# A change to a kernel

A Trainium2 kernel in Tile. Each change is traced through the code before it is run; then its result is given, and at the end why.

## The inputs

From the reference program:

~~~python
D_MODEL = 1024
BATCH = 1
SEQ = 512
DEPTH = 2
EXPAND = 2
D_MIX = EXPAND * D_MODEL
D_CONV = D_MIX // 2
D_RET = D_MIX - D_CONV
CONV_GROUPS = 8
CONV_K = 3
RET_HEADS = 8
RET_HEAD_DIM = D_RET // RET_HEADS
CHUNK = 128
ROPE_BASE = 10000.0
NORM_EPS = 1e-6
IN_COLS = 4 * D_CONV + 4 * D_RET
N_META = 16
EPS = 1e-6
SSD_D_INNER = 2 * D_MODEL
SSD_HEAD_DIM = 64
SSD_HEADS = SSD_D_INNER // SSD_HEAD_DIM
SSD_GROUPS = 8
SSD_HPG = SSD_HEADS // SSD_GROUPS
SSD_STATE = 128
SSD_CONV = 4
SSD_CHUNK = 128
SSD_CONV_DIM = SSD_D_INNER + 2 * SSD_GROUPS * SSD_STATE
SSD_IN_DIM = SSD_D_INNER + SSD_CONV_DIM + SSD_HEADS
MLA_HEADS = 16
MLA_NOPE = 64
MLA_ROPE = 32
MLA_V = 64
MLA_QK = MLA_NOPE + MLA_ROPE
MLA_Q_RANK = 384
MLA_KV_RANK = 256
MLA_IN_DIM = MLA_Q_RANK + MLA_KV_RANK + MLA_ROPE
ROPE_THETA = 10000.0
ATTN_BLOCK = 128
D_FF = 4 * D_MODEL
N_SSD_LAYERS = (DEPTH + 1) // 2
N_MLA_LAYERS = DEPTH // 2
_drawn_inputs = setup_inputs
def setup_inputs(seed=0):
    out = dict(first_inputs(seed))
    for name, value in second_inputs(seed + 1).items():
        if name != "x":
            out[name + "_2"] = value
    return out
def setup_inputs(seed=0):
    import zlib
    import numpy as np
    out = dict(_drawn_inputs(seed))
    spreads = {}
    factors = {'ln_mix_2': 3.541,
     'ln_mlp_2': 3.41,
     'ssd_conv_b_2': 3.505,
     'ssd_norm_2': 5.149,
     'mla_q_a_norm_2': 8.0,
     'mla_kv_a_norm_2': 8.0,
     'mla_q_norm_2': 8.0,
     'mla_k_norm_2': 8.0,
     'ssd_d_2': 4.262}
    for name, (base, spread) in spreads.items():
        noise = np.random.default_rng([zlib.crc32(name.encode()), seed]).standard_normal(out[name].shape)
        drawn = base * np.exp(spread * noise) if base else spread * noise
        out[name] = __import__('jax').numpy.asarray(drawn.astype(out[name].dtype))
    for name, factor in factors.items():
        out[name] = (out[name] * factor).astype(out[name].dtype)
    return out
~~~

## The kernel

This version passes the check below. Parts that the changes do not touch are left out, as marked.

~~~python
import math
from contextlib import ExitStack
import numpy as np
import concourse.bass as bass
import concourse.tile as tile
from concourse import mybir
F32 = mybir.dt.float32
F32R = mybir.dt.float32r
I32 = mybir.dt.int32
BF16 = mybir.dt.bfloat16
AF = mybir.ActivationFunctionType
ALU = mybir.AluOpType
PSUM = bass.MemoryType.PSUM
P = 128
D = 1024
SEQ = 512
META = 16
T2 = SEQ + META
HW = T2 // 2
EPS = 1e-6
RET_HEADS = 8
CAST = 2
# ... lines 23 to 25 left out
class Stream:
# ... lines 27 to 29 left out
        self.plan = []
        self.done = []
        self.pos = 0
    def add(self, key, loads, kt, cols, perm=None, rcols=None, eng=None):
        self.plan.append((key, loads, kt, cols, perm, rcols or cols, eng or self.nc.vector))
    def emit(self, i):
        if i < len(self.done):
            return
        nc = self.nc
        key, loads, kt, cols, perm, rcols, eng = self.plan[i]
        hi = self.pool.tile([P, 2048], F32R, tag="whi", name=f"whi{i}", bufs=2)
        lo = self.pool.tile([P, 2048], F32R, tag="wlo", name=f"wlo{i}", bufs=2)
        raw = self.pool.tile([P, 2048], F32, tag="wraw", name=f"wraw{i}", bufs=2)
# ... lines 43 to 65 stand in the diff
        while len(self.done) <= min(i + 1, len(self.plan) - 1):
            self.emit(len(self.done))
        self.pos += 1
        r = self.done[i]
        self.done[i] = None
        return r
def build(ctx, tc, a, stop=None):
    nc = tc.nc
    V = nc.vector
    out = a["out"]
    cp = ctx.enter_context(tc.tile_pool(name="cp", bufs=1))
    wp = ctx.enter_context(tc.tile_pool(name="wp", bufs=2))
# ... lines 78 to 80 left out
    ws = Stream(tc, wp)
    for l in range(2):
        w_in, w_out = a["w_in"][l], a["w_out"][l]
        for p in range(4):
            for nm, b0 in (("c", 1024), ("x", 2048), ("b", 0), ("z", 3072)):
                c0 = b0 + 256 * p
# ... lines 87 to 89 left out
        for p in range(4):
            for nm, b0 in (("q", 4096), ("k", 5120), ("v", 6144), ("rz", 7168)):
                c0 = b0 + 256 * p
                ws.add((l, nm, p), [(0, w_in[:, c0 : c0 + 256])], 8, 256)
        for q in range(4):
            ws.add((l, "ob", q), [(0, w_out[1024:, 256 * q : 256 * q + 256])], 8, 256)
    sw_in, sw_out = a["ssd_w_in_2"][0], a["ssd_w_out_2"][0]
# ... lines 97 to 103 stand in the diff
        if g == 4:
            for q in range(4):
                ws.add(("so", 0, q), [(0, sw_out[:1024, 256 * q : 256 * q + 256])], 8, 256)
    for q in range(4):
        ws.add(("so", 1, q), [(0, sw_out[1024:1792, 256 * q : 256 * q + 256])], 6, 256)
    ws.add(("so", 2, 0), [(0, sw_out[1792:])], 2, 1024)
    def plan_mlp(i):
        up, dn = a["mlp_w_up_2"][i], a["mlp_w_down_2"][i]
        for f in range(4):
            for q in range(4):
                c0 = 1024 * f + 256 * q
# ... lines 115 to 118 left out
    mw_in, mw_q, mw_kv, mw_out = (a[n][0] for n in ("mla_w_in_2", "mla_w_q_b_2", "mla_w_kv_b_2", "mla_w_out_2"))
    for q in range(2):
        ws.add(("mi", q), [(0, mw_in[:, 256 * q : 256 * q + 256])], 8, 256)
    def perm_i(d, r):
        hv = [(d[:, :, 0:128], r[:, :, 0:128])]
# ... lines 124 to 128 left out
    def perm_q(d, r):
# ... lines 130 to 135 left out
        return [(d[:, :, 256 * i : 256 * i + 256].rearrange("p k (h c) -> p k h c", h=4),
                 r[:, :, :, 64 * i : 64 * i + 64]) for i in range(2)]
# ... lines 138 to 146 stand in the diff
    pairs = pair_ctx.enter_context(tc.tile_pool(name="pairs", bufs=1, space=PSUM))
    PB = [pairs.tile([P, 2, 512], F32, name=f"pb{i}") for i in range(2)]
    BANK = [PB[i // 2][:, i % 2] for i in range(4)] + side
    turn = [0, 0]
    def acc():
        turn[0] += 1
        return BANK[(turn[0] - 1) % 4]
    def acc2():
        turn[1] += 1
        return PB[(turn[1] - 1) % 2]
    ident = cp.tile([P, P], F32, name="ident")
    nc.scalar.dma_start(ident, a["c_ident"])
    ones = cp.tile([P, P], F32, name="ones")
# ... lines 160 to 162 left out
    tri = cp.tile([P, P], F32, name="tri")
    cols = cp.tile([P, 4], F32, name="cols")
    Rx = cp.tile([P, T2], F32, name="Rx")
    vec = cp.tile([P, 3 * P], F32, name="vec")
    xres = cp.tile([P, 8, T2], F32, name="xres")
    V_PRE, V_POST, V_CW, V_LNM, V_LNF = 0, 16, 32, 80, 96
    V_SCW, V_SCB, V_SNG, V_QA, V_KVA = 128, 256, 288, 304, 307
    class Operand:
        def __init__(self, name):
            self.t = [[xp.tile([P, 4, T2], F32R, tag=f"x{q}{i}", name=f"x{q}{i}_{name}") for i in range(2)]
                      for q in "hl"]
        def __call__(self, q, k, cs):
            return self.t[q][k // 4][:, k % 4, cs]
    def gcol(base, i):
        return vec[:, base + i : base + i + 1]
    def prep(X, k, cs, g, src=None):
        src = xres[:, k, cs] if src is None else src
        nc.scalar.activation(X(0, k, cs), src, AF.Identity, scale=g)
        V.scalar_tensor_tensor(X(1, k, cs), src, g, X(0, k, cs).bitcast(F32), ALU.mult, ALU.subtract)
    def mm3(outs, w, wsl, x, nk):
        for k in range(nk):
            for wq, xq in ((0, 0), (0, 1), (1, 0)):
                for ps, cs in outs:
                    nc.tensor.matmul(ps, w[wq][:, k, wsl], x(xq, k, cs), start=(k == 0 and wq + xq == 0),
                                     stop=(k == nk - 1 and wq == 1))
# ... lines 188 to 192 left out
    def mixop(mix):
        return lambda q, k, cs: mix[k][q][:, cs]
    def rsqrt_small(y, m, t):
        V.tensor_scalar(y.bitcast(I32), m.bitcast(I32), -0.5, 1597463007.0, ALU.mult, ALU.add)
        for _ in range(3):
# ... lines 198 to 204 left out
    def split(dst, src, cs, eng=V):
# ... lines 206 to 208 left out
    def sq_acc(mk, dst, k, src, name):
        if k == 0:
            nc.scalar.activation(dst, src, AF.Square)
        else:
            v = mk(name)[:, : src.shape[-1]]
            nc.scalar.activation(v, src, AF.Square)
            nc.gpsimd.tensor_tensor(dst, dst, v, ALU.add)
    def rstd(dst, sums, n, bank):
        ps = bank[:, : sums.shape[-1]]
        nc.tensor.matmul(ps, ones, sums, start=True, stop=True)
        rsqrt_mean(dst, ps, n)
    def rsqrt_mean(dst, ps, n):
        nc.scalar.activation(dst, ps, AF.Sqrt, bias=eps, scale=1.0 / n)
        V.reciprocal(dst, dst)
    def halves(t):
        return t.rearrange("p (h c) -> p h c", h=2)
    CS = QS = slice(META, T2)
    HS = (slice(0, HW), slice(HW, T2))
    PARTS = ((0, 256), (256, 512))
    FULL = ((0, 512),)
    MS = slice(0, SEQ)
# ... lines 230 to 241 stand in the diff
        sums = bp.tile([P, SEQ], F32, name="sums1")
        oS = bp.tile([P, 8, SEQ], F32, name="oS")
        rot = tc.dram_tile([2, P, SEQ], F32, name="rot")
        xraw = oS.rearrange("p k s -> p (k s)").rearrange("p (b d) -> p b d", b=4)
# ... lines 246 to 278 stand in the diff
                    ("ssd_conv_w_2", "o t (k p) -> (o t k) p", 128, 0), ("ssd_conv_b_2", "o (k p) -> (o k) p", 32, 1),
                    ("ssd_norm_2", "o (k p) -> (o k) p", 16, 1), ("mla_q_a_norm_2", "o (k p) -> (o k) p", 3, 1),
                    ("mla_kv_a_norm_2", "o (k p) -> (o k) p", 2, 1)):
# ... lines 282 to 287 stand in the diff
            mt = bp.tile([P, 4, 256], F32, tag="v", name="mt", bufs=2).rearrange("p a b -> p (a b)")
            nc.sync.dma_start(mt[:META], a["meta_tokens_2"])
            for k in range(8):
                nc.tensor.transpose(D1[:, META * k : META * k + META],
                                    mt[:META, P * k : P * k + P], ident[:META, :META])
            V.tensor_copy(xres[:, :, :META], D1[:, : 8 * META].rearrange("p (k t) -> p k t", k=8))
            msq = tmp("msq")
            V.tensor_tensor(msq[:, : 8 * META].rearrange("p (k t) -> p k t", k=8), xres[:, :, :META],
                            xres[:, :, :META], ALU.mult)
            V.tensor_reduce(msq[:, 256 : 256 + META], msq[:, : 8 * META].rearrange("p (k t) -> p t k", k=8),
# ... lines 298 to 304 stand in the diff
            V.tensor_scalar(ang, ang, cols[:, 0:1], None, ALU.mult)
            m12 = oS[:, 2]
# ... lines 307 to 309 left out
            m22 = oS[:, 3]
# ... lines 311 to 315 left out
            first = True
# ... lines 317 to 352 left out
        def dense(key, x, off=META):
            w = ws.next(key)
            res = []
            for n in range(2):
                ps = acc()
# ... lines 358 to 366 stand in the diff
                        ps = acc()[:, :256]
# ... lines 368 to 381 stand in the diff
                    for n, ps in dense((l, "c", p), X):
                        V.tensor_tensor(cR[n], ps, RR, ALU.mult)
                    for n, ps in dense((l, "x", p), X):
# ... lines 385 to 423 left out
            for p in range(4):
# ... lines 425 to 436 left out
                for b in range(0, 4, 2):
                    pss = [acc()[:, :256] for _ in range(2)]
                    for i in range(2):
                        t0 = META + P * (b + i)
# ... lines 441 to 444 left out
                for n, ps in dense((l, "rz", p), X):
                    s = tmp(f"rs{l}{p}{n}")
                    V.tensor_tensor(s, ps, R, ALU.mult)
                    nc.scalar.activation(s, s, AF.Silu)
                    sz.append(s)
                ss = bp.tile([P, 24], F32, tag="ss", name=f"ss{l}{p}", bufs=2)
# ... lines 451 to 477 stand in the diff
                    on = tmp(f"on{l}{h}")
                    for i in range(4):
                        nc.scalar.activation(on[:, P * i : P * i + P], op[:, P * i : P * i + P], AF.Identity,
                                             scale=ss[:, 8 + 4 * n + i : 9 + 4 * n + i])
                    tp = (C0, C1)[n]
                    for i in range(4):
                        nc.tensor.transpose(tp[:, P * i : P * i + P], on[:, P * i : P * i + P], ident)
# ... lines 485 to 488 left out
            Xn = Operand(f"n{l + 1}")
# ... lines 490 to 493 left out
            def residual(i, o0, o1):
                rp = tmp(f"rp{l}{o0}")[:, : o1 - o0]
                rsqrt_mean(rp, (C0, C1)[i][:, :256], D)
                xs = slice(META + o0, META + o1)
                sp_ = (D0, D1)[i][:, :256]
                for k in range(8):
                    eng = V if k % 2 == 0 else nc.gpsimd
                    eng.tensor_tensor(oS[:, k, o0:o1], oS[:, k, o0:o1], rp, ALU.mult)
                for k in range(8):
                    V.scalar_tensor_tensor(xres[:, k, xs], oS[:, k, o0:o1], gcol(V_POST, 8 * l + k),
                                           xres[:, k, xs], ALU.mult, ALU.add)
                    prep(Xn, k, xs, gcol(gbase, k))
                    sq = sqt(f"sqx{l}{k}{o0}")[:, :256]
# ... lines 507 to 512 stand in the diff
                    V.tensor_tensor(oS[:, k], ps, oS[:, k], ALU.add)
# ... lines 514 to 524 stand in the diff
                if u == 1:
                    residual(i, os_.start, os_.stop)
            X = Xn
# ... lines 528 to 538 stand in the diff
            rstd(dst[:, HS[i]], sm[:, HS[i]], n, banks[i])
    with ExitStack() as c2:
        sp = c2.enter_context(tc.tile_pool(name="sp", bufs=1))
        def tmp(name, tag="u", bufs=3):
            return sp.tile([P, T2], F32, tag=tag, name=name, bufs=bufs)
        CH = [(0, META)] + [(META + P * c, P) for c in range(4)]
        small = {n: sp.tile([P, 5, 32], F32, name=n) for n in ("dt", "acs", "wd", "cdec")}
        dt, acs, wd, cdec = (small[n] for n in ("dt", "acs", "wd", "cdec"))
        acsD = tc.dram_tile([32, T2], F32, name="acsD")
        dcol = sp.tile([P, 16], F32, name="dcol")
        for i in range(2):
# ... lines 550 to 555 stand in the diff
        nc.gpsimd.dma_start(ea, a["ssd_a_log_2"].partition_broadcast(P))
        nc.scalar.activation(ea, ea, AF.Exp)
        def conv_silu(ps, j, tag, name):
            u = tmp(f"u{name}")
            V.tensor_tensor(halves(u), ps, halves(Rx), ALU.mult)
            t = sp.tile([P, T2], F32, tag=tag, name=name, bufs=2)
            wc = [gcol(V_SCW, 32 * q + j) for q in range(4)]
            nc.scalar.activation(t, u, AF.Identity, scale=wc[3], bias=gcol(V_SCB, j))
            for q in (2, 1, 0):
                d = 3 - q
                V.scalar_tensor_tensor(t[:, d:], u[:, : T2 - d], wc[q], t[:, d:], ALU.mult, ALU.add)
            nc.scalar.activation(u, t, AF.Tanh)
# ... lines 568 to 578 stand in the diff
            f = [tmp(f"sf{i}", "sz", 3)[:, :160] for i in range(3)] + [tmp("sf3", "rb", 1)[:, :160]]
            x_, e_, s_, q_ = f
            V.memset(x_[:, :32], 0.0)
            V.tensor_copy(x_[:META, :32], D0[:META, :32])
# ... lines 583 to 601 stand in the diff
            nc.tensor.matmul(cs_ps[:, 160:320], ones, e_, start=True, stop=True)
            acf, wdf, cdf = (t.rearrange("p c h -> p (c h)") for t in (acs, wd, cdec))
            V.tensor_copy(acf, cs_ps[:, :160])
            V.tensor_tensor(wdf, cs_ps[:, 160:320], acf, ALU.subtract)
            nc.scalar.activation(wdf, wdf, AF.Exp)
            V.tensor_tensor(wdf, wdf, dtf, ALU.mult)
            nc.scalar.activation(cdf, cs_ps[:, 160:320], AF.Exp)
            aT = tmp("aT")[:32]
            for c, (t0, W) in enumerate(CH):
                tp = (D0, D1)[c % 2][:32, :W]
                nc.tensor.transpose(tp, acs[:W, c, :], ident[:W, :W])
                V.tensor_copy(aT[:, t0 : t0 + W], tp)
            nc.gpsimd.dma_start(acsD, aT)
        mix = []
        def out_pass(i, mix):
# ... lines 617 to 623 stand in the diff
                ps = dense2(w, k if last else k % 2, mixop(mix), len(mix))
                xk = halves(xres[:, k])
                V.tensor_tensor(xk, ps, xk, ALU.add)
                if last:
                    prep(Xn, k, slice(0, T2), gcol(V_LNF, k))
# ... lines 629 to 638 stand in the diff
            w = ws.next(("sz", g))
            sz = []
            for n in range(2):
                t = tmp(f"sz{g}{n}", "sz", 3)
                ps = dense2(w, n, X, 8)
                u = tmp(f"zu{g}{n}")
                V.tensor_tensor(halves(u), ps, halves(Rx), ALU.mult)
# ... lines 646 to 648 left out
            if g == 4:
                out_pass(0, mix)
                mix = []
            gz = [tmp(f"gz{g}{n}", "gz", 3) for n in range(2)]
            prev = None
            hs = slice(4 * g, 4 * g + 4)
            for c, (t0, W) in enumerate(CH):
                ts_ = slice(t0, t0 + W)
                nm = f"{g}_{c}"
                if c in (0, 3):
                    y0 = t0
# ... lines 660 to 670 left out
                M = sp.tile([P, 4, P], F32, tag="M", name=f"M{nm}", bufs=2)
# ... lines 672 to 675 left out
                V.tensor_tensor(M[:W, :, :W], M[:W, :, :W], cb[:W, :W].unsqueeze(1).to_broadcast([W, 4, W]), ALU.mult)
                xd = sp.tile([P, 4, 64], F32, tag="xd", name=f"xd{nm}", bufs=2)
                xt = ctr[:W, P : 3 * P].rearrange("p (h e) -> p h e", h=4)
                V.tensor_tensor(xd[:W], xt, dt[:W, c, hs].unsqueeze(2).to_broadcast([W, 4, 64]), ALU.mult)
                if c > 0:
                    eb = sp.tile([P, 4, P], F32, tag="eb", name=f"eb{nm}", bufs=2)
# ... lines 682 to 693 stand in the diff
                    Bt = sp.tile([P, P], F32, tag="Bt", name=f"Bt{nm}", bufs=2)
                    nc.scalar.copy(Bt[:W], ctr[:W, 3 * P :])
                    st = D1
                    nc.tensor.matmul(st[:, :256], Bt[:W], xw[:W].rearrange("p h e -> p (h e)"), start=True, stop=True)
                    stv = st[:, :256].rearrange("p (h e) -> p h e", h=4)
                    nx = sp.tile([P, 4, 64], F32, tag="prev", name=f"pv{nm}", bufs=2)
# ... lines 700 to 704 left out
                    prev = nx
                if c in (2, 4):
                    ys = slice(y0, t0 + W)
                    for n in range(2):
                        V.scalar_tensor_tensor(gz[n][:, ys], xs[n][:, ys], dcol[:, 2 * g + n : 2 * g + n + 1],
                                               y[n][:, : t0 + W - y0], ALU.mult, ALU.add)
                        nc.gpsimd.tensor_tensor(gz[n][:, ys], gz[n][:, ys], sz[n][:, ys], ALU.mult)
# ... lines 712 to 731 stand in the diff
                nc.gpsimd.dma_start(d2, rs)
                nc.gpsimd.dma_start(rb, d2.rearrange("a b -> (a b)").partition_broadcast(P))
# ... lines 734 to 740 stand in the diff
                for i in range(2):
                    nc.scalar.activation(rb[:, HS[i]], bs[i][:, :HW], AF.Sqrt, bias=eps, scale=1.0 / 1024.0)
                    V.reciprocal(rb[:, HS[i]], rb[:, HS[i]])
            if g == 7:
                out_pass(1, mix)
                mix = []
# ... lines 747 to 751 left out
        Xn, sums = out_pass(2, mix)
        X = Xn
# ... lines 754 to 789 left out
    with ExitStack() as c3:
        mp = c3.enter_context(tc.tile_pool(name="mp", bufs=1))
        R2 = mp.tile([P, T2], F32, name="R2")
        V.tensor_tensor(R2, Rx, Rx, ALU.mult)
        sums = mp.tile([P, T2], F32, name="sums2")
        def tmp(name):
            return mp.tile([P, T2], F32, tag="r", name=name, bufs=3)
# ... lines 797 to 825 left out
        X = Xn
# ... lines 827 to 830 left out
    with c4:
        ap = c4.enter_context(tc.tile_pool(name="ap", bufs=1))
        def tmp(name, tag="tmp", bufs=4):
            return ap.tile([P, T2], F32, tag=tag, name=name, bufs=bufs)
# ... lines 835 to 857 left out
        ps = mdense(5)
# ... lines 859 to 867 left out
        mains = ctx.enter_context(tc.tile_pool(name="mains", bufs=1, space=PSUM))
        BANK[:4] = [mains.tile([P, 512], F32, name=f"main{i}") for i in range(4)]
        cyc = {"acc": [0, BANK[0:2]], "pt": [0, BANK[2:4]], "S": [0, BANK[4:7]]}
        def bank(kind):
            c = cyc[kind]
            c[0] += 1
            return c[1][(c[0] - 1) % len(c[1])]
# ... lines 875 to 882 left out
        tp = side[2]
        for j, c0 in enumerate(KC):
# ... lines 885 to 905 left out
        kS, kP, kR, kT, kU = (kn[:, i] for i in range(5))
# ... lines 907 to 914 left out
        def project(b):
# ... lines 916 to 933 left out
            row = ap.tile([P, SEQ], F32, tag="row", name=f"krow{b}", bufs=2)
# ... lines 935 to 973 left out
            row = ap.tile([P, SEQ], F32, tag="row", name=f"qrow{b}", bufs=2)
            nc.scalar.copy(row, rp)
            tp = bank("acc")
# ... lines 977 to 982 left out
            V.tensor_tensor(rm, tp.rearrange("p (i h c) -> p i h c", i=4, c=32)[:, :, :, 0],
                            Rl[:, 9:13].unsqueeze(2).to_broadcast([P, 4, 4]), ALU.mult)
            V.tensor_scalar(fl(rm), fl(rm), 1.0 / 96.0, EPS, ALU.mult, ALU.add)
            rsqrt_small(fl(rq), fl(rm), fl(rt_))
            V.tensor_tensor(rq, rq, Rl[:, 0:4].unsqueeze(2).to_broadcast([P, 4, 4]), ALU.mult)
            return Qh, Kh, v, rq
        mix = []
        def attend(b, Qh, Kh, v, rq):
            for hp in range(2):
                op = BANK[7]
                for i in range(4):
                    L = META + P * (i + 1)
                    n = P * (i + 1)
                    cs_ = [(0, L)] if L <= 512 else [(0, HW), (HW, T2)]
                    pts = []
                    for e in range(2):
                        h = 2 * hp + e
                        nm = f"{b}{h}{i}"
                        st = ap.tile([P, 8], F32, tag="st", name=f"st{nm}", bufs=4)
                        r_ = rq[:, i, h : h + 1]
                        sps = []
                        for j, (c0, c1_) in enumerate(cs_):
                            sp_ = bank("S")[:, : c1_ - c0]
# ... lines 1006 to 1021 left out
                        pt = ap.tile([P, 5 * P], F32, tag="pT", name=f"pT{nm}", bufs=3)
# ... lines 1023 to 1033 left out
                    for c in range(i + 2):
                        for e in range(2):
# ... lines 1036 to 1040 left out
                            else:
                                nc.tensor.matmul(o, v[:META, 0, 64 * h : 64 * h + 64], pts[e][:META, n : n + P],
                                                 start=False, stop=True)
# ... lines 1044 to 1066 stand in the diff
            dump(nc, a, xres, ident, BANK, xp)
            return
    with ExitStack() as c5:
        mp = c5.enter_context(tc.tile_pool(name="mq", bufs=1))
        R2 = mp.tile([P, SEQ], F32, name="R2b")
        V.tensor_tensor(R2, Rx[:, QS], Rx[:, QS], ALU.mult)
        rt = mp.tile([P, 4, D], F32, name="rt")
        for f in range(4):
            mix = []
            for q in range(4):
                w = ws.next(("up", 1, f, q))
                for n in range(2):
                    nm = f"{f}{q}{n}"
# ... lines 1080 to 1124 left out
def constants():
    f = np.float32
    inv = np.array(INV_FREQ, np.uint32).view(f)
    cols = np.zeros((P, 4), f)
# ... lines 1129 to 1145 left out
            gsel[(r1, r2)[blk % 2], 2 * P + p] = 1.0
    rinv = f(1.0) / (f(10000.0) ** (np.arange(0, 32, 2, dtype=f) / f(32.0)))
# ... lines 1148 to 1158 stand in the diff
        "mla_w_kv_b_2", "mla_q_norm_2", "mla_k_norm_2", "mla_w_out_2", "mlp_w_up_2", "mlp_w_down_2"]
def kernel(**inputs):
# ... lines 1161 to 1175 left out
~~~

## The check

Each version is built for the chip and then run in the instruction-level simulator with its race detector on. The run must end, and the outputs must be finite and agree with the reference within bounds. A version can fail by a data race, a semaphore race, a deadlock, NaN or inf, wrong values, a read of memory that it has not written, or a refusal by the build. The simulator fills memory that was never written with NaN and refuses most reads of bytes that still belong to an earlier tile. Tile gives a tile its slot at its first write; tiles of one tag take their slots in the order in which the code first writes them, while other ready work may be reordered; a deadlock over slots is found when the kernel is built.

## Change 1, to the kernel above

~~~diff
--- before.py
+++ after.py
@@ -43,23 +43,21 @@
         rv = raw[:, : kt * rcols].rearrange("p (k c) -> p k c", k=kt)
         hv = hi[:, : kt * cols].rearrange("p (k c) -> p k c", k=kt)
         lv = lo[:, : kt * cols].rearrange("p (k c) -> p k c", k=kt)
-        wid = 0
         for c0, src in loads:
-            wid = max(wid, c0 + src.shape[1])
             nc.sync.dma_start(rv[:, :, c0 : c0 + src.shape[1]], src.rearrange("(k p) c -> p k c", p=P))
         if perm is not None:
             for (hd, rs), (ld, _) in zip(perm(hv, rv), perm(lv, rv)):
                 nc.scalar.copy(hd, rs)
                 eng.tensor_tensor(ld, rs, hd.bitcast(F32), ALU.subtract)
         else:
-            if wid < cols:
-                nc.vector.memset(hv[:, :, wid:].bitcast(F32), 0.0)
-                nc.vector.memset(lv[:, :, wid:].bitcast(F32), 0.0)
             for k0 in range(0, kt, CAST):
-                s = (slice(None), slice(k0, min(kt, k0 + CAST)), slice(0, wid))
+                s = (slice(None), slice(k0, min(kt, k0 + CAST)))
                 nc.scalar.copy(hv[s], rv[s])
                 eng.tensor_tensor(lv[s], rv[s], hv[s].bitcast(F32), ALU.subtract)
         self.done.append((hv, lv))
+    def peek(self, key):
+        assert self.plan[self.pos][0] == key
+        return self.done[self.pos]
     def next(self, key):
         i = self.pos
         assert self.plan[i][0] == key, (self.plan[i][0], key)
@@ -97,7 +95,7 @@
     for g in range(8):
         ws.add(("sx", g), [(0, sw_in[:, 2048 + 256 * g : 2304 + 256 * g])], 8, 256)
         if g == 0:
-            ws.add("dt", [(0, sw_in[:, 6144:6176])], 8, P)
+            ws.add("dt", [(0, sw_in[:, 6144:6176])], 8, 32)
         ws.add(("sbc", g), [(0, sw_in[:, 4096 + P * g : 4096 + P * g + P]),
                             (P, sw_in[:, 5120 + P * g : 5120 + P * g + P])], 8, 256)
         ws.add(("sz", g), [(0, sw_in[:, 256 * g : 256 * g + 256])], 8, 256)
@@ -138,9 +136,10 @@
     ws.add(("mi", 2), [(0, mw_in[:, 512:672])], 8, 256, perm_i, 160)
     for b in range(4):
         ws.add(("kvb", b), [(0, mw_kv[:, 512 * b : 512 * b + 512])], 2, 512, perm_kv, 512)
-        ws.add(("qb", b), [(0, mw_q[:, 384 * b : 384 * b + 384])], 3, 512, perm_q, 384, nc.gpsimd)
-    for q in range(4):
-        ws.add(("mo", q), [(0, mw_out[:, 256 * q : 256 * q + 256])], 8, 256)
+        ws.add(("qb", b), [(0, mw_q[:, 384 * b : 384 * b + 384])], 3, 512, perm_q, 384, nc.vector if b < 3 else nc.gpsimd)
+    for i in range(2):
+        for q in range(2):
+            ws.add(("mo", i, q), [(0, mw_out[512 * i : 512 * i + 512, 512 * q : 512 * q + 512])], 4, 512)
     plan_mlp(1)
     side = [psum.tile([P, 512], F32, name=f"side{i}") for i in range(4)]
     pair_ctx = ctx.enter_context(ExitStack())
@@ -230,12 +229,13 @@
     HI, LO = slice(64, P), slice(0, 64)
     with ExitStack() as c1:
         bp = c1.enter_context(tc.tile_pool(name="bp", bufs=1))
-        def tmp(name, bufs=8):
+        def tmp(name, bufs=7):
             return bp.tile([P, 512], F32, tag="tmp", name=name, bufs=bufs)
         def sqt(name):
             return bp.tile([P, 512], F32, tag="sqt", name=name, bufs=2)
         C0, C1, D0, D1 = BANK[4:]
         R = bp.tile([P, SEQ], F32, name="R")
+        rc = bp.tile([P, 32], F32, name="rc")
         RR = CR = bp.tile([P, SEQ], F32, name="CR")
         SR = bp.tile([P, SEQ], F32, name="SR")
         Rt = bp.tile([P, 4], F32, name="Rt")
@@ -246,33 +246,39 @@
         def rows(dst, names):
             r0 = 0
             for nm, pat, n in names:
-                nc.scalar.dma_start(dst[r0 : r0 + n], a[nm].rearrange(pat, p=P))
+                nc.scalar.dma_start(dst[r0 : r0 + n, :P], a[nm].rearrange(pat, p=P))
                 r0 += n
-        vrow = bp.tile([P, P], F32, tag="pt2", name="vrow", bufs=1)
-        V.memset(vrow, 0.0)
-        rows(vrow, (("pre_norm", "l (k p) -> (l k) p", 16), ("post_norm", "l (k p) -> (l k) p", 16),
-                    ("conv_w", "l t (k p) -> (l t k) p", 48), ("ln_mix_2", "l (k p) -> (l k) p", 16),
-                    ("ln_mlp_2", "l (k p) -> (l k) p", 16)))
+        vrow = bp.tile([16, 384], F32, tag="st", name="vrow0", bufs=1)
+        rows(vrow, (("pre_norm", "l (k p) -> (l k) p", 16),))
         for h in range(4):
             nc.sync.dma_start(xraw[:, h], a["x"][0, P * h : P * h + P])
             if h == 1:
                 ws.emit(0)
+        vrow1 = bp.tile([96, 512], F32, tag="pm", name="vrow1", bufs=2)
+        rows(vrow1, (("post_norm", "l (k p) -> (l k) p", 16), ("conv_w", "l t (k p) -> (l t k) p", 48),
+                     ("ln_mix_2", "l (k p) -> (l k) p", 16), ("ln_mlp_2", "l (k p) -> (l k) p", 16)))
         nc.scalar.dma_start(cols, a["c_cols"])
-        nc.tensor.transpose(D0[:, :P], vrow, ident)
-        V.tensor_copy(vec[:, :P], D0[:, :P])
+        nc.tensor.transpose(D0[:, :16], vrow[:, :P], ident[:16, :16])
+        V.tensor_copy(vec[:, :16], D0[:, :16])
         X = Operand("l0")
-        for i, (o0, o1) in enumerate(PARTS):
+        def load_x(i):
+            o0, o1 = PARTS[i]
             cs = slice(META + o0, META + o1)
             for k in range(8):
-                tp = acc()[:, :256]
+                tp = side[(k + 1) % 4][:, :256]
                 for b in range(2):
                     nc.tensor.transpose(tp[:, P * b : P * b + P], xraw[:, 2 * i + b, P * k : P * k + P], ident)
                 V.tensor_copy(xres[:, k, cs], tp)
                 prep(X, k, cs, gcol(V_PRE, k))
+            for k in range(8):
                 sq_acc(sqt, sums[:, o0:o1], k, xres[:, k, cs], f"sq0_{k}{i}")
             rstd(R[:, o0:o1], sums[:, o0:o1], D, (C0, C1)[i])
+            V.tensor_tensor(RR[:, o0:o1], R[:, o0:o1], R[:, o0:o1], ALU.mult)
+            if i == 1:
+                nc.tensor.transpose(D0[:, :96], vrow1[:, :P], ident[:96, :96])
+                V.tensor_copy(vec[:, 16:112], D0[:, :96])
         def late_vectors():
-            vr = bp.tile([P, 384], F32, tag="pt1", name="vrow2", bufs=1)
+            vr = bp.tile([P, 384], F32, tag="kt", name="vrow2", bufs=1)
             V.memset(vr[:, P : 2 * P], 0.0)
             r0 = 0
             for nm, pat, n, c in (
@@ -282,6 +288,7 @@
                 nc.sync.dma_start(vr[r0 : r0 + n, P * c : P * c + P], a[nm].rearrange(pat, p=P))
                 r0 = (r0 + n) % P
             nc.sync.dma_start(tri, a["c_tri"])
+            nc.sync.dma_start(rc, a["c_rc"])
             for i in range(2):
                 nc.tensor.transpose(D0[:, P * i : P * i + P], vr[:, P * i : P * i + P], ident)
             V.tensor_copy(vec[:, P:], D0[:, : 2 * P])
@@ -298,7 +305,7 @@
                             mybir.AxisListType.X, ALU.add)
             rstd(Rx[:, :META], msq[:, 256 : 256 + META], D, D1)
         def rotary_tables():
-            pos = bp.tile([P, SEQ], I32, tag="tmp", name="pos", bufs=8)
+            pos = bp.tile([P, SEQ], I32, tag="tmp", name="pos", bufs=7)
             nc.sync.dma_start(pos, a["positions"].partition_broadcast(P).rearrange("q o s -> q (o s)"))
             ang = oS[:, 1]
             V.tensor_copy(ang, pos)
@@ -358,9 +365,11 @@
                 mm3([(ps, slice(off, off + SEQ))], w, slice(P * n, P * n + P), x, 8)
                 res.append((n, ps))
             return res
-        def duo(keys, x, off=META):
+        def duo(keys, x, off=META, ahead=None):
             us = [ws.next(key) for key in keys]
             for i, (o0, o1) in enumerate(PARTS):
+                if ahead:
+                    ahead(i)
                 for u, w in enumerate(us):
                     res = []
                     for n in range(2):
@@ -368,14 +377,14 @@
                         mm3([(ps, slice(off + o0, off + o1))], w, slice(P * n, P * n + P), x, 8)
                         res.append(ps)
                     yield i, slice(o0, o1), u, res
+        def ch(t, c):
+            return t[:, P * c : P * c + P]
         for l in range(2):
             mixc = []
-            V.tensor_tensor(RR[:, :256], R[:, :256], R[:, :256], ALU.mult)
-            V.tensor_tensor(RR[:, 256:], R[:, 256:], R[:, 256:], ALU.mult)
             for p in range(4):
                 cR = [tmp(f"cR{l}{p}{n}") for n in range(2)]
                 if p == 0:
-                    for _, os_, u, pss in duo([(l, "c", 0), (l, "x", 0)], X):
+                    for _, os_, u, pss in duo([(l, "c", 0), (l, "x", 0)], X, META, load_x if l == 0 else None):
                         for n in range(2):
                             V.tensor_tensor(cR[n][:, os_], pss[n], (RR, cR[n])[u][:, os_], ALU.mult)
                 else:
@@ -451,27 +460,40 @@
                 for n in range(2):
                     h = 2 * p + n
                     qT, kT = qk[n], qk[2 + n]
-                    dec = tmp(f"dec{l}{h}")
-                    nc.gpsimd.dma_start(dec, a["c_decay"][h])
-                    pt = []
-                    for j in range(4):
-                        wd = 512 - P * j
-                        sp_ = (C0, C1)[j % 2][:, :wd]
-                        nc.tensor.matmul(sp_, kT[:, P * j : P * j + P], qT[:, P * j :], start=True, stop=True)
-                        t = bp.tile([P, wd], F32, tag=f"pt{j}", name=f"pt{l}{h}{j}", bufs=1)
-                        V.tensor_tensor(t, sp_, dec[:, :wd], ALU.mult)
-                        pt.append(t)
+                    g128 = (1.0 - 2.0 ** (-5 - h)) ** P
+                    A, B = ((C0, C1), (C1, C0))[n]
+                    for c in range(4):
+                        nc.tensor.matmul(ch(A, c), ch(kT, c), ch(qT, c), start=True, stop=True)
+                    pm = bp.tile([P, 512], F32, tag="pm", name=f"pm{l}{h}", bufs=2)
+                    V.scalar_tensor_tensor(pm.rearrange("p (c i) -> p c i", c=4),
+                                           A.rearrange("p (c i) -> p c i", c=4), rc[:, h : h + 1],
+                                           tri[:, None, :].to_broadcast([P, 4, P]), ALU.mult, ALU.mult)
+                    for c in range(3):
+                        nc.tensor.transpose(ch(B, c), ch(kT, c), ident)
+                    kt = bp.tile([P, 384], F32, tag="kt", name=f"kt{l}{h}", bufs=1)
+                    nc.scalar.activation(kt, B[:, :384], AF.Identity, scale=rc[:, 8 + h : 9 + h])
+                    for c in range(3):
+                        nc.tensor.matmul(ch(A, c), ch(kt, c), v[:, c, P * n : P * n + P], start=True, stop=True)
+                    st = bp.tile([P, 384], F32, tag="st", name=f"st{l}{h}", bufs=1)
+                    nc.scalar.copy(ch(st, 0), ch(A, 0))
+                    for c in range(1, 3):
+                        V.scalar_tensor_tensor(ch(st, c), ch(st, c - 1), g128, ch(A, c), ALU.mult, ALU.add)
                     op = (D0, D1)[n]
-                    for i in range(4):
-                        for j in range(i + 1):
-                            nc.tensor.matmul(op[:, P * i : P * i + P], pt[j][:, P * (i - j) : P * (i - j) + P],
-                                             v[:, j, P * n : P * n + P], start=(j == 0), stop=(j == i))
+                    for c in range(4):
+                        nc.tensor.matmul(ch(op, c), ch(pm, c), v[:, c, P * n : P * n + P], start=True, stop=(c == 0))
+                        if c:
+                            nc.tensor.matmul(ch(op, c), ch(qT, c), ch(st, c - 1), start=False, stop=True)
                     sqd = sqt(f"sqd{l}{h}")
                     for i in range(4):
-                        nc.scalar.activation(sqd[:, P * i : P * i + P], op[:, P * i : P * i + P], AF.Square,
+                        nc.scalar.activation(ch(sqd, i), ch(op, i), AF.Square,
                                              accum_out=ss[:, 4 * n + i : 4 * n + i + 1])
-                V.tensor_scalar(ss[:, :8], ss[:, :8], 1.0 / P, EPS, ALU.mult, ALU.add)
+                    V.tensor_scalar(ss[:, 4 * n : 4 * n + 4], ss[:, 4 * n : 4 * n + 4], rc[:, 16 + h : 17 + h], EPS,
+                                    ALU.mult, ALU.add)
                 rsqrt_small(ss[:, 8:16], ss[:, :8], ss[:, 16:])
+                for n in range(2):
+                    h = 2 * p + n
+                    V.tensor_scalar(ss[:, 8 + 4 * n : 12 + 4 * n], ss[:, 8 + 4 * n : 12 + 4 * n],
+                                    rc[:, 24 + h : 25 + h], None, ALU.mult)
                 for n in range(2):
                     h = 2 * p + n
                     op = (D0, D1)[n]
@@ -507,6 +529,8 @@
                     nc.scalar.activation(sq, xres[:, k, xs], AF.Square)
                     nc.tensor.matmul(sp_, ones, sq, start=(k == 0), stop=(k == 7))
                 rsqrt_mean(R[:, o0:o1] if l == 0 else Rx[:, xs], sp_, D)
+                if l == 0:
+                    V.tensor_tensor(RR[:, o0:o1], R[:, o0:o1], R[:, o0:o1], ALU.mult)
             for q in range(2):
                 for n, ps in dense((l, "ob", q), mixop(mixr), 0):
                     k = 2 * q + n
@@ -514,11 +538,14 @@
                     sq_acc(sqt, sums, k, oS[:, k], f"sqo{l}{k}")
             for i, os_, u, pss in duo([(l, "ob", 2), (l, "ob", 3)], mixop(mixr), 0):
                 sp_ = (C0, C1)[i][:, :256]
-                if u == 0:
-                    nc.tensor.matmul(sp_, ones, sums[:, os_], start=True, stop=False)
                 for n in range(2):
                     k = 4 + 2 * u + n
                     V.tensor_tensor(oS[:, k, os_], pss[n], oS[:, k, os_], ALU.add)
+                    if u == 0:
+                        sq_acc(sqt, sums[:, os_], k, oS[:, k, os_], f"sqp{l}{k}{i}")
+                        continue
+                    if k == 6:
+                        nc.tensor.matmul(sp_, ones, sums[:, os_], start=True, stop=False)
                     sq = sqt(f"sqp{l}{k}{i}")[:, :256]
                     nc.scalar.activation(sq, oS[:, k, os_], AF.Square)
                     nc.tensor.matmul(sp_, ones, sq, start=False, stop=(k == 7))
@@ -528,11 +555,10 @@
             if stop == f"b1_{l}":
                 dump(nc, a, xres, ident, BANK, bp)
                 return
-    def dense2(w, n, x, nk, late=False):
+    def dense2(w, n, x, nk):
         ps = acc2()
         outs = [(ps[:, i, :HW], HS[i]) for i in range(2)]
-        for o in ([outs] if not late else [[outs[0]], [outs[1]]]):
-            mm3(o, w, slice(P * n, P * n + P), x, nk)
+        mm3(outs, w, slice(P * n, P * n + P), x, nk)
         return ps[:, :, :HW]
     def rstd2(dst, sm, n, banks):
         for i in range(2):
@@ -550,6 +576,9 @@
             nc.gpsimd.dma_start(
                 dcol[64 * i : 64 * i + 64, :],
                 a["ssd_d_2"][0].rearrange("(j two) -> two j", two=2)[i : i + 1].partition_broadcast(64))
+        e1 = sp.tile([P, 32], F32, name="e1")
+        V.memset(e1, 0.0)
+        V.memset(e1[:, 0:1], 1.0)
         dtb = sp.tile([32, 1], F32, name="dtb")
         nc.gpsimd.dma_start(dtb, a["ssd_dt_bias_2"].rearrange("o h -> h o"))
         ea = sp.tile([P, 32], F32, name="ea")
@@ -568,11 +597,19 @@
             V.scalar_tensor_tensor(t, u, 1.0, t, ALU.add, ALU.mult)
             return t
         V.tensor_scalar(vec[:, V_SCW : V_SNG + 16], vec[:, V_SCW : V_SNG + 16], 0.5, None, ALU.mult)
-        def steps():
-            w = ws.next("dt")
-            ps = dense2(w, 0, X, 8)
+        def first():
+            w = ws.next(("sx", 0))
+            wd_ = ws.peek("dt")
+            pss = [acc2() for _ in range(2)]
             dT = tmp("dT")[:32]
-            V.tensor_tensor(halves(dT), ps[:32], halves(Rx)[:32], ALU.mult)
+            for i in range(2):
+                for n in range(2):
+                    mm3([(pss[n][:, i, :HW], HS[i])], w, slice(P * n, P * n + P), X, 8)
+                mm3([((C0, C1)[i][:32, :HW], HS[i])], wd_, slice(0, 32), X, 8)
+                V.tensor_tensor(dT[:, HS[i]], (C0, C1)[i][:32, :HW], Rx[:32, HS[i]], ALU.mult)
+            ws.next("dt")
+            return [ps[:, :, :HW] for ps in pss], dT
+        def steps(dT):
             nc.scalar.activation(dT, dT, AF.Identity, bias=dtb)
             for c, (t0, W) in enumerate(CH):
                 nc.tensor.transpose(D0[:W, 32 * c : 32 * c + 32], dT[:, t0 : t0 + W], ident[:32, :32])
@@ -583,19 +620,20 @@
             V.tensor_copy(x_[:, 32:], D0[:, 32:160])
             V.scalar_tensor_tensor(e_, x_, -1.0, x_, ALU.mult, ALU.max)
             nc.scalar.activation(e_, e_, AF.Exp, scale=-1.0)
-            V.tensor_scalar(s_, e_, 2.0, None, ALU.add)
+            G = nc.gpsimd
+            G.tensor_scalar(s_, e_, 2.0, None, ALU.add)
             V.reciprocal(s_, s_)
-            V.tensor_tensor(s_, s_, e_, ALU.mult)
-            V.tensor_tensor(e_, s_, s_, ALU.mult)
-            V.tensor_scalar(q_, e_, 1.0 / 17.0, None, ALU.mult)
+            G.tensor_tensor(s_, s_, e_, ALU.mult)
+            G.tensor_tensor(e_, s_, s_, ALU.mult)
+            G.tensor_scalar(q_, e_, 1.0 / 17.0, None, ALU.mult)
             for n in range(15, 1, -2):
-                V.scalar_tensor_tensor(q_, q_, 1.0 / n, e_, ALU.add, ALU.mult)
-            V.scalar_tensor_tensor(q_, q_, 1.0, s_, ALU.add, ALU.mult)
-            V.tensor_scalar(x_, x_, 0.0, None, ALU.max)
+                G.scalar_tensor_tensor(q_, q_, 1.0 / n, e_, ALU.add, ALU.mult)
+            G.scalar_tensor_tensor(q_, q_, 1.0, s_, ALU.add, ALU.mult)
+            G.tensor_scalar(x_, x_, 0.0, None, ALU.max)
             dtf = dt.rearrange("p c h -> p (c h)")
-            V.scalar_tensor_tensor(dtf, q_, 2.0, x_, ALU.mult, ALU.add)
-            V.tensor_scalar(dt[:, 0], dt[:, 0], cols[:, 2:3], None, ALU.mult)
-            V.scalar_tensor_tensor(e_.rearrange("p (c h) -> p c h", c=5), dt, -1.0,
+            G.scalar_tensor_tensor(dtf, q_, 2.0, x_, ALU.mult, ALU.add)
+            G.tensor_scalar(dt[:, 0], dt[:, 0], cols[:, 2:3], None, ALU.mult)
+            G.scalar_tensor_tensor(e_.rearrange("p (c h) -> p c h", c=5), dt, -1.0,
                                    ea.unsqueeze(1).to_broadcast([P, 5, 32]), ALU.mult, ALU.mult)
             cs_ps = D0
             nc.tensor.matmul(cs_ps[:, :160], tri, e_, start=True, stop=True)
@@ -617,7 +655,7 @@
             last = i == 2
             if last:
                 Xn = Operand("m0")
-                sums = tmp("sums", "gq", 1)
+                sums = tmp("sums", "gq", 2)
             for k in range(8):
                 if k % 2 == 0 and not (last and k):
                     w = ws.next(("so", i, k // 2))
@@ -629,10 +667,14 @@
                     sq_acc(tmp, sums, k, xres[:, k], f"ssq{k}")
             return (Xn, sums) if last else None
         for g in range(8):
-            w = ws.next(("sx", g))
-            xs = [conv_silu(dense2(w, n, X, 8, g == 0), 2 * g + n, f"xs{n}", f"xs{g}{n}") for n in range(2)]
             if g == 0:
-                steps()
+                pss, dT = first()
+            else:
+                w = ws.next(("sx", g))
+                pss = [dense2(w, n, X, 8) for n in range(2)]
+            xs = [conv_silu(ps, 2 * g + n, f"xs{n}", f"xs{g}{n}") for n, ps in enumerate(pss)]
+            if g == 0:
+                steps(dT)
             w = ws.next(("sbc", g))
             Bs = conv_silu(dense2(w, 0, X, 8), 16 + g, "Bs", f"Bs{g}")
             Cs = conv_silu(dense2(w, 1, X, 8), 24 + g, "Cs", f"Cs{g}")
@@ -682,12 +724,14 @@
                     nc.scalar.activation(eb, ab, AF.Exp)
                     nc.gpsimd.tensor_tensor(eb, eb, Cs[:, ts_].unsqueeze(1).to_broadcast([P, 4, P]), ALU.mult)
                 for n in range(2):
-                    for i in range(2):
-                        h = 2 * n + i
-                        o = y[n][64 * i : 64 * i + 64, t0 - y0 : t0 - y0 + W]
-                        nc.tensor.matmul(o, xd[:W, h], M[:W, h, :W], start=True, stop=(c == 0))
-                        if c > 0:
-                            nc.tensor.matmul(o, prev[:, h], eb[:, h], start=False, stop=True)
+                    for cross in range(2 if c > 0 else 1):
+                        for i in range(2):
+                            h = 2 * n + i
+                            o = y[n][64 * i : 64 * i + 64, t0 - y0 : t0 - y0 + W]
+                            if not cross:
+                                nc.tensor.matmul(o, xd[:W, h], M[:W, h, :W], start=True, stop=(c == 0))
+                            else:
+                                nc.tensor.matmul(o, prev[:, h], eb[:, h], start=False, stop=True)
                 if c < 4:
                     xw = sp.tile([P, 4, 64], F32, tag="xw", name=f"xw{nm}", bufs=2)
                     V.tensor_tensor(xw[:W], xt, wd[:W, c, hs].unsqueeze(2).to_broadcast([W, 4, 64]), ALU.mult)
@@ -712,20 +756,19 @@
             sqs = []
             rb = tmp(f"rb{g}", "rb", 1)
             if g < 7:
-                sp2 = D1
+                sq = [tmp(f"gq{g}{n}", "gq", 2) for n in range(2)]
                 for n in range(2):
-                    sq = tmp(f"gq{g}{n}", "gq", 1)
-                    nc.scalar.activation(sq, gz[n], AF.Square)
-                    for i in range(2):
-                        nc.tensor.matmul(sp2[64 * i : 64 * i + 1, :HW], ones[:, 0:1], sq[:, HS[i]], start=(n == 0),
-                                         stop=(n == 1))
-                row = rb[0:1]
-                for i in range(2):
-                    nc.scalar.copy(row[:, HS[i]], sp2[64 * i : 64 * i + 1, :HW])
+                    nc.scalar.activation(sq[n], gz[n], AF.Square)
+                V.tensor_tensor(sq[0], sq[0], sq[1], ALU.add)
+                for i in range(4):
+                    nc.tensor.matmul(D1[32 * i : 32 * i + 32, :132], e1, sq[0][:, 132 * i : 132 * i + 132],
+                                     start=True, stop=True)
+                row = sp.tile([P, 132], F32, tag="row", name=f"row{g}", bufs=1)
+                nc.scalar.copy(row, D1[:, :132])
                 rs, rm, rt_ = (sp.tile([48, 11], F32, tag=f"rs{i}", name=f"rs{g}{i}", bufs=2) for i in range(3))
                 d1 = tc.dram_tile([48, 11], F32, name=f"gd{g}")
                 d2 = tc.dram_tile([48, 11], F32, name=f"ge{g}")
-                nc.gpsimd.dma_start(d1.rearrange("a b -> (a b)").unsqueeze(0), row)
+                nc.gpsimd.dma_start(d1.rearrange("(q a) b -> q (a b)", q=4), row.rearrange("(q r) c -> q r c", r=32)[:, 0])
                 nc.gpsimd.dma_start(rm, d1)
                 V.tensor_scalar(rm, rm, 1.0 / 1024.0, EPS, ALU.mult, ALU.add)
                 rsqrt_small(rs, rm, rt_)
@@ -734,7 +777,7 @@
             else:
                 bs = [C0, C1]
                 for n in range(2):
-                    sq = tmp(f"gq{g}{n}", "gq", 1)
+                    sq = tmp(f"gq{g}{n}", "gq", 2)
                     nc.scalar.activation(sq, gz[n], AF.Square)
                     for i in range(2):
                         nc.tensor.matmul(bs[i][:, :HW], ones, sq[:, HS[i]], start=(n == 0), stop=(n == 1))
@@ -1044,23 +1087,28 @@
                 m = mix_tile(f"a{b}{hp}")
                 split(m, op, slice(0, SEQ))
                 mix.append(m)
+        cyc["acc"][1] = BANK[:4]
         cur = project(0)
         for b in range(4):
             nxt = project(b + 1) if b < 3 else None
+            cyc["acc"][1] = BANK[:2]
             attend(b, *cur)
             cur = nxt
-        Xn = Operand("m1")
-        sums = tmp("asums")[:, :SEQ]
-        for q in range(4):
-            w = ws.next(("mo", q))
-            for n in range(2):
-                ps = acc()
-                mm3([(ps, slice(0, SEQ))], w, slice(P * n, P * n + P), mixop(mix), 8)
-                k = 2 * q + n
+        for i, ks in enumerate((mix[:4], mix[4:])):
+            if i == 1:
+                Xn = Operand("m1")
+                sums = tmp("asums")[:, :SEQ]
+            per = 4
+            for k in range(8):
+                if k % per == 0:
+                    w = ws.next(("mo", i, k // per))
+                ps = acc() if i else bank("acc")
+                mm3([(ps, slice(0, SEQ))], w, slice(P * (k % per), P * (k % per) + P), mixop(ks), len(ks))
                 xk = xres[:, k, QS]
                 V.tensor_tensor(xk, ps, xk, ALU.add)
-                prep(Xn, k, QS, gcol(V_LNF, 8 + k))
-                sq_acc(tmp, sums, k, xk, f"asq{k}")
+                if i == 1:
+                    prep(Xn, k, QS, gcol(V_LNF, 8 + k))
+                    sq_acc(tmp, sums, k, xk, f"asq{k}")
         X = Xn
         rstd(Rx[:, QS], sums, D, BANK[4])
         if stop == "mla":
@@ -1148,11 +1196,12 @@
     ang = (np.arange(T2, dtype=f)[None, :] * rinv[np.arange(64) % 16, None]).astype(np.float64)
     co, si = np.cos(ang), np.sin(ang)
     rope = np.stack([np.concatenate([co[:32], si[32:]]), co, si]).astype(f)
-    lg = np.log1p(-np.exp2(-5.0 - np.arange(RET_HEADS, dtype=np.float64)))
-    d = np.arange(512)[None, :] - np.arange(P)[:, None]
-    dec = np.where(d >= 0, np.exp(lg[:, None, None] * np.maximum(d, 0)[None]), 0.0) * P ** -0.5
+    gam = 1.0 - np.exp2(-5.0 - np.arange(RET_HEADS, dtype=np.float64))[None, :]
+    j = np.arange(P)[:, None]
+    rc = np.concatenate([gam ** -(j + 1.0) * P ** -0.5, gam ** (P - 1.0 - j) * P ** -0.5,
+                         gam ** (2.0 * (j + 1)) / P, gam ** (j + 1.0)], axis=1)
     return {"c_ident": np.eye(P, dtype=f), "c_cols": cols, "c_sel": sel, "c_gsel": gsel, "c_rope": rope,
-            "c_tri": np.triu(np.ones((P, P), f)), "c_decay": dec.astype(f)}
+            "c_tri": np.triu(np.ones((P, P), f)), "c_rc": rc.astype(f)}
 _INS = ["x", "positions", "pre_norm", "w_in", "conv_w", "w_out", "post_norm", "meta_tokens_2", "ln_mix_2",
         "ln_mlp_2", "ssd_w_in_2", "ssd_conv_w_2", "ssd_conv_b_2", "ssd_dt_bias_2", "ssd_a_log_2", "ssd_d_2",
         "ssd_norm_2", "ssd_w_out_2", "mla_w_in_2", "mla_q_a_norm_2", "mla_w_q_b_2", "mla_kv_a_norm_2",
~~~

### Trace

1. Hunks in order.
- `emit`: zero padding removed; `peek` added.
- "dt" planned with 32 columns; "qb" cast engine; "mo" becomes four [512, 512] pieces.
- `bp`: tag "tmp" 8→7; new `rc`; `vrow0` (tag "st"), `vrow1` (tag "pm"), `vrow2` (tag "kt"); `load_x` called from `duo`; `RR` moved.
- Retention rewritten in chunks: `pm`, `kt`, `st`, banks C0/C1/D0/D1.
- "ob" sums partly through `sq_acc`.
- SSD: `e1`, `first()`, softplus chain moved to GpSimd, `y` matmuls reordered, "gq" 1→2, group sum via D1 column tiles, new `row` and its DMA.
- MLA: `cyc["acc"]` widened for `project(0)`; output projection in two passes.
- Constants: `c_rc` replaces `c_decay`.

2. `emit` without padding. "dt" now has `cols` = 32 = source width, so `rv` is [P, 8, 32], fully loaded. "sbc" loads 128+128 = 256. "mo": 4×512 = 2048 columns, exactly the tile. Some plan lines are left out; no printed entry is narrower than its `cols`.

3. Weight slots, `bufs=2`. `first()`: `next(("sx",0))` emits sx0 and dt; `peek("dt")` returns `done[pos]`, already emitted. `ws.next("dt")` comes after all reads of both and emits sbc0, which needs sx0's slot; sx0's matmuls wait on nothing from sbc0. Two live at most.

4. `load_x`. `vec[:, :16]` is written before the first `prep`. Banks `side[(k+1)%4]`: k=0→C1, k=2→D1, k=3→C0, k=7→C0; each is copied out before reuse. `xraw` is `oS`: could the conv block write `oS` before `load_x(1)` reads blocks 2 and 3? Both calls lie inside the first `duo` at p=0, ahead of any later code. `vec[:, 16:112]` is written at i=1; conv weights at 32..79 are read after `duo` ends (those lines are left out). Columns 112..127 are now unwritten; the highest user is `V_LNF` 96+15 = 111. `RR` halves are written in `load_x` and, for layer 1, in `residual`. `CR` aliases `RR`; its rotary rewrite is left out.

5. Tags. `vrow0` frees "st" after one transpose, `vrow1` frees its "pm" slot in `load_x(1)`, and `vrow2` frees "kt" in `late_vectors`. The call site of `late_vectors`, which also loads `rc` and `tri`, is left out. With "tmp" at 7: `sz` takes 2 and `on` 1 or 2, and `dec` is gone. The lines making `qk` and releasing `on` are left out, so the count stays open.

6. Retention arithmetic. `A[j,i] = k_j·q_i`, scaled by γ^-(j+1)/√128 and `tri` (j ≤ i); the missing γ^(i+1) enters as γ^(2(i+1))/128 on the sum of squares and γ^(i+1) on the rstd. `kt` carries γ^(127−j), so the cross term gives γ^(128+i−j) after the final factor. `st[c] = γ^128·st[c−1] + A[c]`. For h=0, γ^-128 ≈ 58, which is finite. In `op`, each chunk's start matmul is followed at once by its accumulate, so a later start clears only finished bits.

7. "ob" sums. For u=0, k=4,5 are added to `sums` (k≠0 branch); at k=6 `ones·sums` starts the group; `sq` of k=6,7 accumulate. All eight terms are counted once.

8. `first()`. Output `C0[:32, :264]`, stationary [128, 32]; `pss[n][:, i]` are four separate banks. `V.tensor_tensor(dT, psum, Rx[:32])` has one PSUM input, and all operands start at partition 0. For g>0, both `dense2` results are live in PB0 and PB1, two tiles for two results. Tag "u" (3 slots): `dT`, `uxs00`, `uxs01`, then `aT` after `dT` is released. Fits.

9. GpSimd chain, operands. `s_`, `e_`, `q_`, `x_`, `dt`, `cols`, `ea` are all SBUF; the reads of `D0` ahead of the chain remain `V.tensor_copy`. The Trainium skill, "GPSIMD Engine Reference", bars PSUM for this engine, and that rule is met. Ordering against `V.reciprocal` is Tile's.

10. GpSimd chain, instruction. `G.tensor_scalar` and `G.tensor_tensor` are ordinary. `G.scalar_tensor_tensor` appears 7+1+1+1 = 10 times. Can GpSimd run it? Every printed use in the passing version is on `V`; where that code alternates engines (`eng = V if k % 2 == 0 else nc.gpsimd`) it does so for `tensor_tensor` only and keeps the fused form on `V`. The Trainium skill, "VectorE: DVE Perf Modes", lists the instruction only among Vector instructions, and the Trainium skill does not say whether GpSimd has it. No line closes this. If the engine lacks it, the build stops. Open, and serious.

11. `y` matmuls. New order: start at partitions 0–63, start at 64–127, then both accumulates. A start clears bits only in the quadrants it writes; i=0 covers quadrants 0–1 and i=1 covers 2–3, so neither group clears the other's bits.

12. Group sum. 4×132 = 528 = T2. `e1` is [128, 32] with column 0 set, so partition 32i holds the sum and the other rows hold zeros. Output starts 0/32/64/96 are listed column tile positions. All of `D1[:, :132]` is written before the copy. `d1` viewed as [4, 132], 12×11 = 132, keeps token order. The source `row.rearrange("(q r) c -> q r c", r=32)[:, 0]` steps 32 partitions in its leading dim. The Trainium skill, "DMA: Bandwidth & Descriptors", forbids partition steps in non-leading dims only; a leading step of 32 is new and not confirmed by any line. SBUF in `sp` grows by one "gq" slot 2112 B, `row` 528 B (544 B padded) and `e1` 128 B; the total cannot be formed.

13. MLA. `project(0)` and `project(1)` both run with `BANK[:4]`, since the reset follows `project(b+1)`; "pt" banks are first used in `attend(0)`, and Tile orders the shared tiles. The counter modulo 2 stays in range. Output pass i=0 uses `mix[:4]` with rows 0..511, pass i=1 rows 512..1023; `nk` = 4 matches `kt` = 4. Columns `512·(k//4) + 128·(k%4)` match block k. Both passes follow the loop. `Xn` is written only in the second.

14. Weighing. The arithmetic, accumulation flags and first writes close. Open items by order met: `G.scalar_tensor_tensor` in `steps`, judged at build on every schedule; the partition-stepped DMA source and `sp` space, also build matters; the 7-slot "tmp" tag, a possible build-time deadlock resting on omitted lines. The fused instruction on GpSimd ranks first. The forecast is that the build refuses the kernel.

Verdict before the run: the build refuses it (chance of passing: 22 in 100).

### Result

The version was refused by the build.

~~~text
ValueError: I-7923: Engine Pool is invalid for TensorScalarPtr instruction. Must be DVE. A scalar_tensor_tensor runs only on the Vector engine (DVE), and the compiler refuses the program. Use nc.vector.scalar_tensor_tensor
  line 1222, in kernel: build(ctx, tc, a)
  line 677, in build: steps(dT)
  line 630, in steps: G.scalar_tensor_tensor(q_, q_, 1.0 / n, e_, ALU.add, ALU.mult)
~~~

## Trying a fix

Step 10 found this fault. The message's Pool engine is `G = nc.gpsimd`, and line 630 is the first of its ten fused calls, reached from `steps(dT)`. A repair needs separate GpSimd multiplies and adds at all four printed places, keeping the chain there.

~~~diff
--- before.py
+++ after.py
@@ -628,12 +628,16 @@
             G.tensor_scalar(q_, e_, 1.0 / 17.0, None, ALU.mult)
             for n in range(15, 1, -2):
-                G.scalar_tensor_tensor(q_, q_, 1.0 / n, e_, ALU.add, ALU.mult)
-            G.scalar_tensor_tensor(q_, q_, 1.0, s_, ALU.add, ALU.mult)
+                G.tensor_scalar(q_, q_, 1.0 / n, None, ALU.add)
+                G.tensor_tensor(q_, q_, e_, ALU.mult)
+            G.tensor_scalar(q_, q_, 1.0, None, ALU.add)
+            G.tensor_tensor(q_, q_, s_, ALU.mult)
             G.tensor_scalar(x_, x_, 0.0, None, ALU.max)
             dtf = dt.rearrange("p c h -> p (c h)")
-            G.scalar_tensor_tensor(dtf, q_, 2.0, x_, ALU.mult, ALU.add)
-            G.tensor_scalar(dt[:, 0], dt[:, 0], cols[:, 2:3], None, ALU.mult)
-            G.scalar_tensor_tensor(e_.rearrange("p (c h) -> p c h", c=5), dt, -1.0,
-                                   ea.unsqueeze(1).to_broadcast([P, 5, 32]), ALU.mult, ALU.mult)
+            G.tensor_scalar(q_, q_, 2.0, None, ALU.mult)
+            G.tensor_tensor(dtf, q_, x_, ALU.add)
+            G.tensor_tensor(dt[:, 0], dt[:, 0], cols[:, 2:3].to_broadcast([P, 32]), ALU.mult)
+            ev = e_.rearrange("p (c h) -> p c h", c=5)
+            G.tensor_scalar(ev, dt, -1.0, None, ALU.mult)
+            G.tensor_tensor(ev, ev, ea.unsqueeze(1).to_broadcast([P, 5, 32]), ALU.mult)
             cs_ps = D0
             nc.tensor.matmul(cs_ps[:, :160], tri, e_, start=True, stop=True)
~~~

No fused call remains on GpSimd, and the arithmetic keeps its order in fp32 on SBUF operands. The column of `cols` becomes a broadcast tensor, since the refused instruction's name speaks of a pointer scalar. No tile or slot is added. The refusal came before the partition-stepped `row` DMA, the "mo" passes and the final placement, so a hidden second fault there, or a shortage of SBUF, is the main risk. Chance of passing: 77 in 100.

The patched version passed the check.

The run confirms that the build accepts the chain on GpSimd once no fused call is left there, and the check's outputs stay within bounds; the patched version was not run on a chip. The patch cures the fault for the check and keeps the move to GpSimd. It gives up the fused form: ten instructions become twenty. Whether the pointer form with `cols[:, 2:3]` also needed replacing was not tested alone. No other printed line needs mending.

## Why change 1 failed

The rule comes from the message: a `scalar_tensor_tensor` runs only on the Vector engine. The operands are all in SBUF, so the refusal concerns the kind of instruction, not its memory. Before the change every line that was moved to `G` was written with `V.`, which kept the fused calls on the engine that has them.

On a chip. The build refuses this version, so no program exists and nothing reaches a chip.

The trace in hindsight. The forecast was right. Step 10 decided it, from the use of the fused form on `V` alone. The other doubts of step 14 are closed for the check: the patched version keeps the `row` DMA with its 32-partition step, "gq" at 2 and "tmp" at 7, and it was built and passed. `first()` and `peek` (steps 3, 8) were simulated there too.

Step 2 is false in saying that no printed entry is narrower than its `cols`: `("mi", 2)` loads 160 columns against 256 and `"qb"` loads 384 against 512; both take the `perm` branch, which the change leaves alone. Step 3 is false in one detail: the earlier `ws.next` for `(1, "ob", 3)` has already emitted sx0, so `next(("sx", 0))` emits only dt. Neither error bears on the refusal. Steps 2, 4 and 5 rested on left-out lines.

To carry over. When a chain of Vector instructions is moved to `nc.gpsimd`, check each instruction kind against the engine as well as its operands' memory: `scalar_tensor_tensor` is accepted only on the Vector engine.
